# A change to a kernel

A Trainium2 kernel in raw Bass. Each change is traced through the code before it is run; then its result is given, and at the end why.

## The inputs

From the reference program:

~~~python
D_MODEL = 2048
BATCH = 1
SEQ = 1024
DEPTH = 1
CHUNK = 64
EPS = 1e-6
NEG_INF = -1e30
A_HEADS = 6
A_DK = 128
A_DV = 128
A_QF = A_HEADS * A_DK
A_WIDTH = A_HEADS * A_DV
B_HEADS = 5
B_DH = 128
B_WIDTH = B_HEADS * B_DH
B_PREV_CHUNKS = 8
B_BAND = B_PREV_CHUNKS + 1
REL_CLIP = 128
C_HEADS = 5
C_DK = 64
C_DV = 128
C_QK = C_HEADS * C_DK
C_WIDTH = C_HEADS * C_DV
ROPE_BASE = 10000.0
D_MIX = A_WIDTH + B_WIDTH + C_WIDTH
SPLIT_SIZES = (A_QF, A_QF, A_WIDTH, A_WIDTH,
               B_WIDTH, B_WIDTH, B_WIDTH, B_WIDTH,
               C_QK, C_QK, C_WIDTH, C_WIDTH)
D_IN = 2 * A_QF + 2 * A_WIDTH + 4 * B_WIDTH + 2 * C_QK + 2 * C_WIDTH
kernel_name = "hybrid_hgrn2_bandattn_retention"
_drawn_inputs = setup_inputs
def setup_inputs(seed: int = 0) -> dict:
    key = jax.random.key(seed)
    ks = jax.random.split(key, 8)
    x = jax.random.normal(ks[0], (BATCH, SEQ, D_MODEL), jnp.float32)
    w_in = jax.random.normal(ks[1], (DEPTH, D_MODEL, D_IN), jnp.float32) * D_MODEL ** -0.5
    norm_gain = 1.0 + 0.05 * jax.random.normal(ks[2], (DEPTH, D_MODEL), jnp.float32)
    lb_logits = 0.5 * jax.random.normal(ks[3], (DEPTH, A_QF), jnp.float32)
    hgrn_norm_gain = 1.0 + 0.05 * jax.random.normal(ks[4], (DEPTH, A_DV), jnp.float32)
    rel_bias = 0.1 * jax.random.normal(ks[5], (DEPTH, B_HEADS, 2 * REL_CLIP + 1), jnp.float32)
    w_out = jax.random.normal(ks[6], (DEPTH, D_MIX, D_MODEL), jnp.float32) * D_MIX ** -0.5
    final_gain = 1.0 + 0.05 * jax.random.normal(ks[7], (D_MODEL,), jnp.float32)
    return {"x": x, "w_in": w_in, "norm_gain": norm_gain, "lb_logits": lb_logits,
            "hgrn_norm_gain": hgrn_norm_gain, "rel_bias": rel_bias, "w_out": w_out,
            "final_gain": final_gain}
def setup_inputs(seed=0):
    import zlib
    import numpy as np
    out = dict(_drawn_inputs(seed))
    spreads = {}
    factors = {'hgrn_norm_gain': 3.414, 'rel_bias': 29.628}
    for name, (base, spread) in spreads.items():
        noise = np.random.default_rng([zlib.crc32(name.encode()), seed]).standard_normal(out[name].shape)
        drawn = base * np.exp(spread * noise) if base else spread * noise
        out[name] = __import__('jax').numpy.asarray(drawn.astype(out[name].dtype))
    for name, factor in factors.items():
        out[name] = (out[name] * factor).astype(out[name].dtype)
    return out
~~~

## The kernel

This version passes the check below. Parts that the changes do not touch are left out, as marked.

~~~python
from contextlib import ExitStack
import numpy as np
import concourse.bass as bass
from concourse import mybir
F32 = mybir.dt.float32
F32R = mybir.dt.float32r
I8 = mybir.dt.int8
ALU = mybir.AluOpType
ACT = mybir.ActivationFunctionType
AX_X = mybir.AxisListType.X
P = 128
D_MODEL, SEQ = 2048, 1024
KB = D_MODEL // P
GRAN = 4
NG = KB // GRAN
BLK = SEQ // P
HALF = 512
EPS = 1e-6
NEG_INF = -1e30
SAFE = 40.0
A_HEADS, A_DK = 6, 128
B_HEADS, B_DH, B_BAND = 5, 128, 5
C_HEADS, C_DK = 5, 64
# ... lines 24 to 27 left out
TB = 4 * A_HEADS
TC = TB + 4 * B_HEADS
TO = TC + 3 * C_HEADS
IN_PAIRS = 15
IN_TILES = 2 * IN_PAIRS
IN_STEPS = 7 * IN_PAIRS
IN_GRANULES = 2 * IN_STEPS
IN_RAWS = 6
STD = TO - IN_TILES
DIRECT = TO - 3
# ... lines 38 to 43 stand in the diff
B11, B12, B21, B22 = (0, 0), (0, 1), (1, 0), (1, 1)
C11, C12, C21, C22 = (0, 0), (0, 1), (1, 0), (1, 1)
PRODUCTS = [
# ... lines 47 to 55 left out
IN_PRODUCTS = [M2, M5, M1, M6, M7, M3, M4]
STEPS = PAIRS * len(PRODUCTS)
OPEN = 4
# ... lines 59 to 71 stand in the diff
M0_C, M1_C = M0_B + B_HEADS * B_M0, M1_B + B_HEADS * B_M1
PARTS_C = A_HEADS * A_PARTS
M0_O = M0_C + C_HEADS * C_M0
# ... lines 75 to 86 stand in the diff
    cos = np.tile(np.cos(ang).astype(np.float32).T, (4, 1))
    sin = np.tile(np.sin(ang).astype(np.float32).T, (4, 1))
    dec = np.zeros((C_HEADS, P, 2 * P + 2), np.float32)
    for h in range(C_HEADS):
        lg = np.log1p(-np.exp2(-5.0 - h))
        rel = t[None, :] - t[:, None]
        dec[h, :, 0:P] = np.where(rel >= 0, np.exp(lg * np.maximum(rel, 0)), 0.0)
# ... lines 94 to 102 stand in the diff
    with ExitStack() as ctx:
        def sb(name, shape, dt=F32):
            return ctx.enter_context(nc.sbuf_tensor(name, shape, dt))
        def sem(name):
            return ctx.enter_context(nc.semaphore(name))
# ... lines 108 to 112 left out
        at = next_at()
# ... lines 114 to 124 left out
        arena = sb("arena", [P, 16, SEQ])
# ... lines 126 to 131 left out
        ident = sb("ident", [P, P])
        ones = sb("ones", [P, P], F32R)
        part_at = next_at()
        part_hi = sb("part_hi", [P, HALF], F32R)
        part_lo = sb("part_lo", [P, HALF], F32R)
        stage = sb("stage", [P, SEQ])
        x_even = over("x_even", [P, SEQ], part_at)
# ... lines 139 to 145 stand in the diff
        lb_all = sb("lb_all", [P, 4, A_HEADS])
        lb_now = sb("lb_now", [P, 4, 1])
        end_dec = sb("end_dec", [P, BLK])
        row_max = sb("row_max", [P, 2, 1])
        row_sum = sb("row_sum", [P, 2, 1])
        row_inv = sb("row_inv", [P, 2, 1])
        wait_pad = sb("wait_pad", [P, 3])
# ... lines 153 to 155 left out
        def arr(n):
            return arena[:, n, :]
        ones_f32 = stage[:, 0:P]
        def blocks(n):
            return arena[:, n, :].rearrange("p (c t) -> p c t", c=BLK)
        T2, GATE, VT, V, Y, ST, KDT, QE = range(8)
        K, LV1, LV0, B, T3, T1, Q, SC = range(8, 16)
# ... lines 163 to 177 stand in the diff
            return P if p + 1 >= B_BAND else 0
        def in_raw_buf(m):
# ... lines 180 to 197 left out
        mix = [ctx.enter_context(nc.psum_tensor(f"mix{n}", [P, SEQ], F32)) for n in range(2)]
        def bank(s):
            return prj[(s // 2) % 2][:, half(s % 2)]
        def mixb(n):
            return mix[n][:, :].rearrange("p (c t) -> p c t", c=BLK)
        const_in = sem("const_in")
# ... lines 204 to 208 left out
        z0_in = sem("z0_in")
        z1_in = sem("z1_in")
        z2_in = sem("z2_in")
        z3_in = sem("z3_in")
# ... lines 213 to 221 left out
        in_comb_lo = sem("in_comb_lo")
# ... lines 223 to 233 left out
        filled = [sem("mix0_filled"), sem("mix1_filled")]
        drained = [sem("mix0_drained"), sem("mix1_drained")]
# ... lines 236 to 241 left out
        masks_ready = sem("masks_ready")
# ... lines 243 to 249 left out
        silu_done = sem("silu_done")
        z_clamped = sem("z_clamped")
        z_exp = sem("z_exp")
        z_log = sem("z_log")
        z_sig = sem("z_sig")
        z_loglb = sem("z_loglb")
# ... lines 256 to 276 stand in the diff
        first_part_used = sem("first_part_used")
        osq_ready = sem("osq_ready")
# ... lines 279 to 336 left out
        IN_COMBS = HK * (len(IN_PRODUCTS) - 1)
# ... lines 338 to 413 left out
        def _(sp):
# ... lines 415 to 453 left out
            def store_tile(g):
                sp.wait_ge(tile_evicted, g - IN_TILES + 1)
                sp.dma_start(z_dram[g], stage[:]).then_inc(z_stored, 16)
            sp.dma_start(gain_sb[:], gain).then_inc(gain_in, 16)
# ... lines 458 to 468 left out
            sp.dma_start(ident[:], ident_d).then_inc(const_in, 16)
            sp.dma_start(fgain_sb[:], fgain).then_inc(const_in, 16)
            sp.dma_start(hgain_sb[:], hgain).then_inc(const_in, 16)
            sp.dma_start(lb_all[:, 3, :], lbl).then_inc(const_in, 16)
# ... lines 473 to 483 left out
            for st in range(OPEN, IN_STEPS):
# ... lines 485 to 488 left out
                for idx in comb_at.get(st, ()):
                    load_in_comb(idx)
# ... lines 491 to 497 stand in the diff
            late = [k for k, sp_of in enumerate(spills) if sp_of[0] + 6 >= IN_STEPS]
            def store_two(v):
                for k in late:
# ... lines 501 to 527 left out
            def load_raw(n):
                j, p = divmod(n // 2, PAIRS)
                for m, ab in zip(raw_of[n], PRODUCTS[j][0]):
                    if m >= RAWS:
                        sp.wait_ge(w_split, W0 + raw_granule[m - RAWS] + 1)
                    sp.dma_start(raw_buf(m), wo[p, ab, n % 2]).then_inc(raw_in[m % RAWS], 16)
# ... lines 534 to 625 left out
        def _(pe):
            def nothing():
                pass
            def in_product(n, rows):
# ... lines 630 to 633 left out
                for i in rows:
                    pe.wait_ge(in_comb_lo, HK * j + (i + 1 if j == 0 else HK))
# ... lines 636 to 662 left out
                        stages[k // 2]()
            def fill(n, before):
# ... lines 665 to 671 stand in the diff
                    last = nc.tensor.transpose(mixb(n)[:, c, :], blocks(src)[:, c, :], ident[:])
                last.then_inc(filled[n], 1)
            def a_vtr(u):
                return transposes(0, VT, z2_in, 16 * (u + 1), A_M0 * u + 4)
            def part_sums(out, use):
                pe.wait_ge(parts_split, use + 1)
                nc.tensor.matmul(out, ones[:], part_hi[:], start=True, stop=False)
                return nc.tensor.matmul(out, ones[:], part_lo[:], start=False, stop=True)
            def a_diag(u):
                def stage():
                    pe.wait_ge(rstd_ready, 3)
                    pe.wait_ge(k_ready, u + 1)
                    pe.wait_ge(silu_done, 2 * u + 1)
                    fill(1, A_M1 * u)
                    for c in range(BLK):
                        for at in range(0, P, ROWS):
                            last = nc.tensor.matmul(mixb(1)[at:at + ROWS, c, at:at + ROWS],
                                                    blocks(K)[:, c, at:at + ROWS], blocks(Q)[:, c, at:at + ROWS],
# ... lines 690 to 725 stand in the diff
                def stage():
                    pe.wait_ge(drained[1], A_M1 * u + 5)
                    pe.wait_ge(drained[0], A_M0 * u + 5)
                    for c in range(BLK - 1):
                        last = nc.tensor.matmul(mixb(1)[:, c, :], blocks(KDT)[:, c, :],
                                                blocks(V)[:, c, :], start=True, stop=True)
                    last.then_inc(filled[1], 1)
                return stage
# ... lines 734 to 740 stand in the diff
                                                blocks(SC)[:, c, :], start=True, stop=(c == 0))
                        if c > 0:
                            last = nc.tensor.matmul(mixb(0)[:, c, :], blocks(ST)[:, c, :],
                                                    blocks(QE)[:, c, :], start=False, stop=True)
                    last.then_inc(filled[0], 1)
                return stage
            def sum_squares(n, use, half, before):
                def stage():
                    cols = slice(half * HALF, half * HALF + HALF)
                    if half == 0:
                        fill(n, before)
                    last = part_sums(mix[n][:, cols], use + half)
# ... lines 753 to 759 stand in the diff
                nk = max(2, min(p + 1, B_BAND))
                first, out_at = max(p, nk - 1) + 1 - nk, score_at(p)
# ... lines 762 to 768 left out
                last.then_inc(filled[0], 1)
            def b_ptr(i, p):
# ... lines 771 to 775 left out
                last.then_inc(filled[1], 1)
            def b_pv(i, p):
# ... lines 778 to 783 left out
                last.then_inc(filled[1], 1)
            def b_visit(i, n):
                def stage():
                    if 2 <= n <= BLK or n == BLK + 2:
                        b_pv(i, min(n, BLK + 1) - 2)
                    if n < BLK:
                        b_scores(i, n)
                    if 1 <= n < BLK or n == BLK + 1:
                        b_ptr(i, min(n, BLK) - 1)
# ... lines 793 to 799 left out
            def c_scores(i):
                def stage():
                    pe.wait_ge(c_k, i + 1)
                    pe.wait_ge(c_rot, i + 1)
                    fill(1, M1_C + C_M1 * i + 1)
                    for c in range(BLK):
                        last = nc.tensor.matmul(mixb(1)[:, c, :], blocks(CK)[:, c, :],
                                                blocks(CQK)[:, c, :], start=True, stop=True)
                    last.then_inc(filled[1], 1)
                return stage
            def c_state(i):
                def stage():
                    pe.wait_ge(drained[1], M1_C + C_M1 * i + 1)
                    fill(0, M0_C + C_M0 * i + 1)
                    kt = arena[:, CKT, 0:BLK * C_DK].rearrange("p (c k) -> p c k", c=BLK)
                    for c in range(BLK - 1):
                        last = nc.tensor.matmul(mixb(0)[0:C_DK, c, :], kt[:, c, :],
                                                blocks(V)[:, c, :], start=True, stop=True)
                    last.then_inc(filled[0], 1)
                return stage
            def c_out(i):
                def stage():
                    pe.wait_ge(drained[0], M0_C + C_M0 * i + 2)
                    pe.wait_ge(c_qd, i + 1)
                    fill(1, M1_C + C_M1 * i + 2)
                    for c in range(BLK):
                        last = nc.tensor.matmul(mixb(1)[:, c, :], blocks(V)[:, c, :],
                                                blocks(CSC)[:, c, :], start=True, stop=(c == 0))
                        if c > 0:
                            last = nc.tensor.matmul(mixb(1)[:, c, :], blocks(CST)[:, c, :],
                                                    blocks(CQD)[:, c, :], start=False, stop=True)
                    last.then_inc(filled[1], 1)
# ... lines 832 to 850 left out
            def put(slot, *parts):
                before = stages[slot]
                def stage():
                    before()
                    for part in parts:
                        part()
                stages[slot] = stage
# ... lines 858 to 870 stand in the diff
                put(b + 22, a_ss(u, 0))
                put(b + 24 if u < A_HEADS - 1 else b + 23, a_ss(u, 1))
# ... lines 873 to 889 left out
            for g in range(IN_TILES, TO):
                first = 2 * NG * (g - IN_TILES)
# ... lines 892 to 927 left out
        def _(act):
            def nothing():
                pass
            def exp(out, src, **kw):
                return nc.scalar.activation(out, src, ACT.Exp, **kw)
# ... lines 933 to 939 left out
            def sigmoid_exp(m, at=T2):
                act.wait_ge(silu_clamped, m + 1)
                exp(arr(at), arr(at), scale=-1.0).then_inc(silu_exp, 1)
            def sigmoid_ln(m, at=T2):
                act.wait_ge(silu_exp, m + 1)
                ln(arr(at), arr(at), bias=1.0).then_inc(silu_log, 1)
            def sigmoid_inv(m, at=T2):
                act.wait_ge(silu_log, m + 1)
                exp(arr(at), arr(at), scale=-1.0).then_inc(silu_sig, 1)
            def sigmoid(m, at=T2):
                sigmoid_exp(m, at)
                sigmoid_ln(m, at)
                sigmoid_inv(m, at)
# ... lines 953 to 955 left out
            def part_high(src):
                nc.scalar.activation(part_hi[:], src, ACT.Copy).then_inc(parts_hi, 1)
# ... lines 958 to 960 left out
            def store_y(u):
                act.wait_ge(y_ready, u + 1)
                act.dma_start(y_dram[u], arr(Y)).then_inc(y_stored, 16)
# ... lines 964 to 1026 left out
            def load_z(t, dst, arrived):
                z_ready(t)
                act.dma_start(arr(dst), z_dram[t]).then_inc(arrived, 16)
            pe_slot = {"next": IN_TILES}
            def evict_until(slot):
                while pe_slot["next"] < DIRECT and 2 * NG * (pe_slot["next"] - IN_TILES + 1) <= slot:
                    g = pe_slot["next"]
                    pe_slot["next"] += 1
                    act.wait_ge(w_used, std_used(g))
                    if g > IN_TILES:
                        act.wait_ge(z_stored, 16 * (g - IN_TILES))
                    nc.scalar.activation(stage[:], prj[std_pair(g)][:], ACT.Copy).then_inc(tile_evicted, 1)
            def a_z_first(u):
                act.wait_ge(z_clamped, u + 1)
                exp(arr(LV1), arr(LV1), scale=-1.0).then_inc(z_exp, 1)
                act.wait_ge(z_exp, u + 1)
                if u == 0:
                    act.wait_ge(y_stored, 16)
# ... lines 1045 to 1064 stand in the diff
            first_hi_of(1)
            first_hi_of(2)
            in_w_high(1)
# ... lines 1068 to 1075 left out
            for v in range(IN_STEPS):
# ... lines 1077 to 1083 left out
                if v == 3 * IN_PAIRS:
                    in_rms(1, 1)
                if v == 4 * IN_PAIRS:
# ... lines 1087 to 1093 stand in the diff
                    exp(lb_all[:, 0, :], lb_all[:, 0, :]).then_inc(lb_exp, 1)
                    act.wait_ge(rel_wide, 2)
# ... lines 1096 to 1098 left out
                if v == 6 * IN_PAIRS + 7:
                    a_z_first(0)
                if v == 6 * IN_PAIRS + 8:
# ... lines 1102 to 1158 stand in the diff
            def norm_first(n_o, o_fills, gate, m):
                act.wait_ge(silu_done, gate)
                act.wait_ge(filled[n_o], o_fills)
                nc.scalar.activation(arr(T2), mix[n_o][:], ACT.Square).then_inc(osq_ready, 1)
# ... lines 1163 to 1167 left out
            def norm_ln(n_ss, ss_fills, stored):
                act.wait_ge(filled[n_ss], ss_fills)
                act.wait_ge(y_stored, stored)
                act.wait_ge(ones_ready, 2)
                ln(arr(Y), mix[n_ss][:], scale=1.0 / P, bias=eps_sb[:, 0:1]).then_inc(drained[n_ss], 1)
            def norm_exp(n_ss, ss_fills):
                act.wait_ge(drained[n_ss], ss_fills)
                exp(arr(Y), arr(Y), scale=-0.5).then_inc(orms_ready, 1)
# ... lines 1176 to 1188 left out
            def b_unit(i):
# ... lines 1190 to 1196 left out
                if last:
                    act.dma_start(dec, dec_d[0]).then_inc(cdec_in, 16)
# ... lines 1199 to 1245 left out
            def c_unit(i):
                b, m, late = C_AT[i], 2 * A_HEADS + B_HEADS + i, i == C_HEADS - 2
# ... lines 1248 to 1368 left out
        def _(dve):
            def nothing():
                pass
            tt = nc.vector.tensor_tensor
            ts = nc.vector.tensor_scalar
# ... lines 1374 to 1451 left out
            def in_accumulate(st):
                j, p = divmod(st, IN_PAIRS)
                dve.wait_ge(w_used, in_used(st))
                if j > 0:
                    dve.wait_ge(in_acc_done, st - IN_PAIRS + 1)
# ... lines 1457 to 1464 left out
            def in_scale(k):
# ... lines 1466 to 1472 left out
                tt(out, out, by, ALU.mult).then_inc(in_scaled, 1)
            def h_low(s):
                k = H_ROWS[s]
                dve.wait_ge(h_hi, s + 1)
# ... lines 1477 to 1485 stand in the diff
                                      relrow[:, REL - 1:REL].to_broadcast([B_HEADS, BAND + P - REL + 2])
                                      ).then_inc(rel_wide, 1)
            def bounds():
# ... lines 1489 to 1491 left out
                tt(lb_all[:, 2, :], lb_all[:, 0, :], lb_all[:, 1, :], ALU.mult).then_inc(start_dve, 1)
                dve.wait_ge(start_dve, 3)
                tt(lb_all[:, 0, :], lb_all[:, 2, :], lb_all[:, 2, :], ALU.subtract).then_inc(start_dve, 1)
                dve.wait_ge(start_dve, 4)
                ts(lb_all[:, 1, :], lb_all[:, 0, :], -1.0, 1.0, ALU.mult, ALU.add).then_inc(start_dve, 1)
# ... lines 1497 to 1546 stand in the diff
                            row = early + size * odd
                            last = nc.vector.tensor_copy(blocks(SC)[early:early + size, odd::2, late:late + size],
                                                         mixb(m)[row:row + size, odd::2, late:late + size])
# ... lines 1550 to 1563 stand in the diff
                dve.wait_ge(z_loglb, u + 1)
                dve.wait_ge(z_under, u + 1)
                dve.wait_ge(lb_copied, u + 1)
                stt(out=arr(LV0), in0=arr(LV0), scalar=lb_now[:, 2, :], in1=arr(B), op0=ALU.mult,
                    op1=ALU.add).then_inc(z_sum, 1)
                dve.wait_ge(z_log, u + 1)
                dve.wait_ge(z_sum, u + 1)
                tt(arr(LV0), arr(LV0), arr(T3), ALU.subtract).then_inc(logf_ready, 1)
            def a_key(u):
# ... lines 1573 to 1614 stand in the diff
                tt(blocks(SC), mixb(1), ident[:, None, :].to_broadcast([P, BLK, P]),
                   ALU.mult).then_inc(drained[1], 1)
# ... lines 1617 to 1645 stand in the diff
            def rms_y(u, m, n, scale):
                dve.wait_ge(orms_ready, m + 1)
                stt(out=arr(Y), in0=mix[n][:], scalar=scale, in1=arr(Y), op0=ALU.mult,
                    op1=ALU.mult).then_inc(drained[n], 1)
            def gate_y(gate, n, o_drain):
                dve.wait_ge(drained[n], o_drain)
                dve.wait_ge(silu_done, gate)
                tt(arr(Y), arr(Y), arr(GATE), ALU.mult).then_inc(y_ready, 1)
# ... lines 1654 to 1668 left out
            for v in range(IN_STEPS):
# ... lines 1670 to 1683 left out
                    for q in range(3 * v - 3, min(3 * v, HK)):
                        in_add_square(q)
# ... lines 1686 to 1692 stand in the diff
                        in_scale(k)
                if v in h_at:
# ... lines 1695 to 1697 left out
                    a_head(0)
                if v == 6 * IN_PAIRS + 9:
# ... lines 1700 to 1713 stand in the diff
                a_unit(u)
            def b_block(i, p):
                nk = min(p + 1, B_BAND)
                w, m = nk * P, p % 2
                dve.wait_ge(filled[0], M0_B + B_M0 * i + 2 + p)
                if p >= 2:
                    dve.wait_ge(filled[1], M1_B + B_M1 * i + 2 * p - 3)
                stt(out=arr(BP[m])[:, 0:w], in0=mix[0][:, score_at(p):score_at(p) + w], scalar=B_DH ** -0.5,
                    in1=bias[:, 0:w][:, ::-1], op0=ALU.mult, op1=ALU.add).then_inc(drained[0], 1)
                dve.wait_ge(drained[0], M0_B + B_M0 * i + 2 + p)
# ... lines 1724 to 1728 left out
                ts(arr(BP[m])[:, 0:w], arr(BP[m])[:, 0:w], row_inv[:, m, :], None,
                   ALU.mult).then_inc(p_ready, 1)
            def b_out(i, p):
                if p == 0:
                    dve.wait_ge(y_stored, 16 * (B0 + i) + 16)
                dve.wait_ge(filled[1], M1_B + B_M1 * i + 2 * p + 2)
                nc.vector.tensor_copy(blocks(Y)[:, p, :], mixb(1)[:, 5, :]).then_inc(drained[1], 1)
            def b_qk(i):
                landed(TB + 4 * i, BQ, z0_in, A_HEADS + i + 1).then_inc(bq_ready, 1)
                landed(TB + 4 * i + 1, BK, z3_in, i + 1).then_inc(bq_ready, 1)
            def b_low(i):
                for n, (lo, hi) in enumerate(((BQ, BQH), (BK, BKH))):
                    dve.wait_ge(bq_high, 2 * i + n + 1)
                    tt(arena_r[:, lo, :], arr(lo), arena_r[:, hi, :].bitcast(F32), ALU.subtract).then_inc(bq_low, 1)
# ... lines 1743 to 1746 left out
            def b_unit(i):
                last = i == B_HEADS - 1
                dve.wait_ge(bias_ready, 2 * i + 2)
                for n in range(BLK + 2):
                    if n == BLK + 1:
                        if last:
                            landed(TC, CQK, z0_in, A_HEADS + B_HEADS + 1).then_inc(cq_ready, 1)
# ... lines 1754 to 1823 left out
            def c_unit(i):
                g, m, late = TC + 3 * i, 2 * A_HEADS + B_HEADS + i, i == C_HEADS - 2
# ... lines 1826 to 1911 left out
            def add_square(q):
# ... lines 1913 to 1916 left out
                cols = half(c[1])
# ... lines 1918 to 1948 left out
def layouts(x, w_in, norm_gain, lb_logits, hgrn_norm_gain, rel_bias, w_out, final_gain):
    sizes = [A_HEADS * A_DK] * 4 + [B_HEADS * B_DH] * 4 + [C_HEADS * C_DK] * 2 + [C_HEADS * P] * 2
    at = np.concatenate([[0], np.cumsum(sizes)])
    aq, af, ai, ag, bq, bk, bv, bg, cq, ck, cv, cg = [int(n) for n in at[:-1]]
    cols = []
# ... lines 1954 to 1960 left out
    cols = np.concatenate(cols)
# ... lines 1962 to 1980 left out
    out = nc.dram_tensor("outT", (KB, P, SEQ), F32, kind="ExternalOutput").ap()
# ... lines 1982 to 1985 left out
~~~

## The check

Each version is built for the chip and then run in the instruction-level simulator with its race detector on. The run must end, and the outputs must be finite and agree with the reference within bounds. A version can fail by a data race, a semaphore race, a deadlock, NaN or inf, wrong values, a read of memory that it has not written, or a refusal by the build. The simulator fills memory that was never written with NaN and refuses most reads of bytes that still belong to an earlier tile. The race detector takes semaphore waits and drains, with what follows from them, as order. Queue order serves between TensorE's matmuls and transposes, except in the row-tile case below; on another engine it does not order a compute instruction's write after an earlier compute instruction's read, whatever the distance. It also counts as data races, when nothing orders them, two engines on one PSUM bank and 32-partition quadrant, reads included; two matmuls from different row tiles of one tiling mode into one bank and quadrant; and two Pool instructions in which different Q7 cores both read or both write the same 16 partitions, the cores being counted from each operand's start partition. A wait on an engine's compute instruction covers its earlier compute instructions. Most reads of SBUF or PSUM bytes last written under another tensor's name are refused, padding included.

## Change 1, to the kernel above

~~~diff
--- before.py
+++ after.py
@@ -38,6 +38,7 @@
 W0 = IN_GRANULES + NG * STD
 A_FROM, A_EACH, B_FROM, B_EACH = -4, 20, 121, 12
 A_LATE = 2
+LEVEL_AT = [8, 9, 11, 12, 13, 15, 16]
 C_AT = [183, 192, 201, 210]
 PAIRS, HK = D_MODEL // P // 2, KB // 2
 A11, A12, A21, A22 = range(4)
@@ -59,13 +60,13 @@
 GRANULES = 2 * STEPS
 RAWS = 8
 YSLOTS = 4
-LEVELS = [64, 32, 16, 8, 4, 2, 1]
+LEVELS = [1, 2, 4, 8, 16, 32, 64]
 NL = len(LEVELS)
-NM = NL - 1
-WIDE = 2
+SMALL = 5
 ROWS = 32
+OPERANDS = NL + 1
 A_M0, A_M1 = 6, 7
-A_PARTS = 3
+A_PARTS = 2
 B_M0, B_M1 = 1 + BLK, 2 * BLK
 C_M0, C_M1 = 3, 3
 M0_B, M1_B = A_HEADS * A_M0, A_HEADS * A_M1
@@ -75,12 +76,10 @@
 def shape_tables():
     t = np.arange(P)
     ident = np.eye(P, dtype=np.float32)
-    level = np.zeros((P, NL - WIDE, P), np.float32)
-    for n, size in enumerate(LEVELS[WIDE:]):
+    level = np.zeros((P, SMALL, P), np.float32)
+    for n, size in enumerate(LEVELS[0:SMALL]):
         same = (t[:, None] // (2 * size)) == (t[None, :] // (2 * size))
         level[:, n] = same & ((t[:, None] // size) % 2 == 0) & ((t[None, :] // size) % 2 == 1)
-    start = np.ones((P, HALF), np.float32)
-    start[:, ::P] = 0
     half = C_DK // 2
     freq = np.float32(10000.0) ** (-np.linspace(0.0, 1.0, half, dtype=np.float32))
     ang = np.arange(SEQ, dtype=np.float32)[:, None] * freq[None, :].astype(np.float32)
@@ -94,9 +93,9 @@
         dec[h, :, P:2 * P] = np.exp(lg * (t + 1.0))[None, :]
         dec[h, :, 2 * P] = np.exp(lg * (P - 1 - t))
         dec[h, :, 2 * P + 1] = np.exp(lg * P)
-    return {"ident": ident, "level": level, "start": start,
+    return {"ident": ident, "level": level,
             "rot": np.stack([cos, sin]), "dec": dec}
-def build(nc, xT, wi, w, wo, gain, lbl, hgain, relb, fgain, ident_d, level_d, start_d, rot_d, dec_d, outT):
+def build(nc, xT, wi, w, wo, gain, lbl, hgain, relb, fgain, ident_d, level_d, rot_d, dec_d, outT):
     y_dram = nc.dram_tensor("y_scratch", (UNITS, P, SEQ), F32, kind="Internal").ap()
     z_dram = nc.dram_tensor("z_scratch", (TO, P, SEQ), F32, kind="Internal").ap()
     rel_dram = nc.dram_tensor("rel_scratch", (B_HEADS, BAND + P), F32, kind="Internal").ap()
@@ -139,7 +138,7 @@
         x_entry = [x_even, stage]
         in_raws = [over(f"in_raw{m}", [P, HALF], (at + 15 * row, at + 31 * row, rstd_at)[m // 2] + m % 2 * row // 2)
                    for m in range(IN_RAWS)]
-        level = sb("level", [P, NL - WIDE, P], I8)
+        level = sb("level", [P, SMALL, P], I8)
         gain_sb = sb("gain_sb", [P, KB])
         fgain_sb = sb("fgain_sb", [P, KB])
         hgain_sb = sb("hgain_sb", [P, 1])
@@ -163,15 +162,12 @@
         BQ, BK, BP0, BP1, BT0, BT1, BIAS = Q, K, B, LV0, LV1, SC, ST
         BQH, BKH = T3, KDT
         CQK, CK, CQD, CSC, CST, CKT, CCOS, CSIN, CDEC = Q, K, B, LV0, LV1, SC, ST, KDT, QE
-        level_f32 = arena[:, SC, 0:(NL - WIDE) * P].rearrange("p (l t) -> p l t", l=NL - WIDE)
-        start_f32 = arena[:, Q, 0:HALF]
+        level_f32 = arena[:, SC, 0:SMALL * P].rearrange("p (l t) -> p l t", l=SMALL)
         relrow = arena[0:B_HEADS, Q, HALF:HALF + REL]
         rel_wide_row = arena[0:B_HEADS, T3, 0:BAND + P]
-        LV = [LV0, LV1]
         bias = arena[:, BIAS, 0:BAND]
         BP, BT = [BP0, BP1], [BT0, BT1]
         dec = arena[:, CDEC, 0:2 * P + 2]
-        scan_mask = sb("scan_mask", [P, HALF], I8)
         def half(n):
             return slice(n * HALF, n * HALF + HALF)
         def score_at(p):
@@ -256,21 +252,11 @@
         z_under = sem("z_under")
         z_sum = sem("z_sum")
         logf_ready = sem("logf_ready")
-        b_ready = sem("b_ready")
         k_ready = sem("k_ready")
         lb_copied = sem("lb_copied")
-        near_diff = sem("near_diff")
-        near_exp = sem("near_exp")
-        near_prod = sem("near_prod")
-        lv_diff = sem("lv_diff")
-        lv_exp = sem("lv_exp")
+        f_ready = sem("f_ready")
+        total_ready = sem("total_ready")
         lv_ready = sem("lv_ready")
-        qe_exp = sem("qe_exp")
-        qe_ready = sem("qe_ready")
-        kd_diff = sem("kd_diff")
-        kd_exp = sem("kd_exp")
-        kd_ready = sem("kd_ready")
-        end_ready = sem("end_ready")
         state_ready = sem("state_ready")
         parts_hi = sem("parts_hi")
         parts_split = sem("parts_split")
@@ -491,7 +477,6 @@
                 if st == 6 * IN_PAIRS + 6:
                     sp.wait_ge(w_used, 2 * 6 * IN_PAIRS)
                     sp.dma_start(level_f32, level_d).then_inc(const_in, 16)
-                    sp.dma_start(start_f32, start_d).then_inc(const_in, 16)
                     sp.dma_start(relrow, relb).then_inc(const_in, 16)
                 if st in x_at:
                     load_x(x_at[st])
@@ -665,7 +650,7 @@
                 if not (isinstance(before, int) and before == 0):
                     pe.wait_ge(drained[n], before)
             def transposes(n, src, wait, value, before):
-                pe.wait_ge(const_in, 112)
+                pe.wait_ge(const_in, 96)
                 pe.wait_ge(wait, value)
                 fill(n, before)
                 for c in range(BLK):
@@ -690,36 +675,31 @@
                                                     start=True, stop=True)
                     last.then_inc(filled[1], 1)
                 return stage
-            def a_near(u):
-                def stage():
-                    fill(0, A_M0 * u + 3)
-                    part_sums(mix[0][:, 0:HALF], A_PARTS * u).then_inc(filled[0], 1)
-                return stage
             def a_level(u, n):
                 def stage():
                     m = n % 2
-                    pe.wait_ge(lv_ready, 2 * (NM * u + n + 1))
+                    pe.wait_ge(lv_ready, OPERANDS * u + n + 1)
                     fill(m, (A_M0 * u + n // 2) if m == 0 else (A_M1 * u + 1 + n // 2))
                     size = LEVELS[n]
                     for c in range(BLK):
-                        if n < WIDE:
+                        if n >= SMALL:
                             for early in range(0, P, 2 * size):
                                 late = early + size
                                 out_row = early + size * (c % 2)
                                 last = nc.tensor.matmul(
                                     mixb(m)[out_row:out_row + size, c, late:late + size],
-                                    blocks(LV[n % 2])[:, c, early:early + size],
-                                    blocks(LV[n % 2])[:, c, late:late + size], start=True, stop=True)
+                                    blocks(K)[:, c, early:early + size],
+                                    blocks(QE)[:, c, late:late + size], start=True, stop=True)
                         else:
                             for at in range(0, P, ROWS):
-                                part = blocks(LV[n % 2])[:, c, at:at + ROWS]
-                                last = nc.tensor.matmul(mixb(m)[at:at + ROWS, c, at:at + ROWS], part, part,
-                                                        start=True, stop=True)
+                                last = nc.tensor.matmul(mixb(m)[at:at + ROWS, c, at:at + ROWS],
+                                                        blocks(K)[:, c, at:at + ROWS],
+                                                        blocks(QE)[:, c, at:at + ROWS], start=True, stop=True)
                     last.then_inc(filled[m], 1)
                 return stage
             def a_kdtr(u):
                 def stage():
-                    transposes(1, T3, kd_ready, u + 1, A_M1 * u + 4)
+                    transposes(1, K, lv_ready, OPERANDS * (u + 1), A_M1 * u + 4)
                     a_vtr(u)
                 return stage
             def a_state(u):
@@ -734,7 +714,7 @@
             def a_out(u):
                 def stage():
                     pe.wait_ge(drained[1], A_M1 * u + 6)
-                    pe.wait_ge(qe_ready, u + 1)
+                    pe.wait_ge(lv_ready, OPERANDS * (u + 1))
                     fill(0, A_M0 * u + 5)
                     for c in range(BLK):
                         last = nc.tensor.matmul(mixb(0)[:, c, :], blocks(V)[:, c, :],
@@ -753,7 +733,7 @@
                     last.then_inc(first_part_used if half == 0 else filled[n], 1)
                 return stage
             def a_ss(u, half):
-                return sum_squares(1, A_PARTS * u + 1, half, A_M1 * u + 6)
+                return sum_squares(1, A_PARTS * u, half, A_M1 * u + 6)
             def b_scores(i, p):
                 pe.wait_ge(bq_low, 2 * i + 2)
                 fill(0, M0_B + B_M0 * i + 1 + p)
@@ -858,13 +838,8 @@
             for u in range(A_HEADS):
                 b = A_FROM + A_EACH * u + (A_LATE if u == 0 else 0)
                 put(b + 7, a_diag(u))
-                put(b + 8, a_level(u, 0))
-                put(b + 9, a_level(u, 1))
-                put(b + 11, a_level(u, 2))
-                put(b + 12, a_level(u, 3))
-                put(b + 13, a_level(u, 4))
-                put(b + 15, a_level(u, 5))
-                put(b + 16, a_near(u))
+                for n, at in enumerate(LEVEL_AT):
+                    put(b + at, a_level(u, n))
                 put(b + 17, a_kdtr(u))
                 put(b + 18, a_state(u))
                 put(b + 20, a_out(u))
@@ -1045,20 +1020,13 @@
                 ln(arr(T3), arr(LV1), bias=1.0).then_inc(z_log, 1)
             def a_z_second(u):
                 act.wait_ge(lb_copied, u + 1)
+                act.wait_ge(z_under, u + 1)
                 ln(arr(B), arr(LV1), scale=lb_now[:, 0, :], bias=1.0).then_inc(z_loglb, 1)
-                act.wait_ge(z_under, u + 1)
                 act.wait_ge(z_log, u + 1)
                 exp(arr(K), arr(T3), scale=-1.0).then_inc(z_sig, 1)
-            def kd_exp_of(u):
-                act.wait_ge(kd_diff, u + 1)
-                exp(arr(T3), arr(T3)).then_inc(kd_exp, 1)
-            def qe_exp_of(u):
-                act.wait_ge(b_ready, 2 * u + 2)
-                exp(arr(QE), arr(B)).then_inc(qe_exp, 1)
-                exp(end_dec[:, :], blocks(B)[:, :, P - 1]).then_inc(end_ready, 1)
-            def lv_exp_of(u, n):
-                act.wait_ge(lv_diff, 2 * (NM * u + n + 1))
-                exp(arr(LV[n % 2]), arr(LV[n % 2])).then_inc(lv_exp, 1)
+            def a_forget(u):
+                act.wait_ge(logf_ready, u + 1)
+                exp(arr(LV0), arr(LV0)).then_inc(f_ready, 1)
             act.wait_ge(gain_in, 16)
             first_hi_of(0)
             in_w_high(0)
@@ -1087,7 +1055,7 @@
                     in_rms(0, 2)
                 if v == 6 * IN_PAIRS + 4:
                     act.wait_ge(w_used, 2 * 6 * IN_PAIRS)
-                    load_z(0, K, z0_in)
+                    load_z(0, B, z0_in)
                     load_z(1, T1, z1_in)
                 if v == 6 * IN_PAIRS + 5:
                     act.wait_ge(start_dve, 1)
@@ -1102,57 +1070,47 @@
                     a_z_second(0)
                 if v == 6 * IN_PAIRS + 9:
                     sigmoid(0, Q)
-                if v == 6 * IN_PAIRS + 13:
-                    kd_exp_of(0)
-                    lv_exp_of(0, 0)
-            act.wait_ge(in_comb_lo, HK + IN_COMBS)
-            lv_exp_of(0, 1)
+                if v == 6 * IN_PAIRS + 10:
+                    a_forget(0)
             h_high(12)
             act.wait_ge(w_used, IN_GRANULES)
             load_z(2, VT, z2_in)
-            qe_exp_of(0)
             h_high(13)
             def a_unit(u):
                 b = A_FROM + A_EACH * u
                 if u > 0:
                     a_z_first(u)
                     a_z_second(u)
-                    sigmoid(2 * u, Q)
+                    sigmoid_exp(2 * u, Q)
+                    a_forget(u)
+                    sigmoid_ln(2 * u, Q)
+                    sigmoid_inv(2 * u, Q)
                     norm_first(0, A_M0 * u, 2 * u, u - 1)
-                    kd_exp_of(u)
-                    qe_exp_of(u)
-                    lv_exp_of(u, 0)
                     norm_second(u)
                     norm_ln(1, A_M1 * u, 16 * u)
                     norm_exp(1, A_M1 * u)
                     evict_until(b + 4)
                 act.wait_ge(silu_done, 2 * u + 1)
                 load_z(4 * u + 3, T1, z1_in)
-                if u > 0:
-                    lv_exp_of(u, 1)
+                if u < A_HEADS - 1:
+                    act.wait_ge(z_sum, u + 1)
+                    load_z(4 * u + 4, B, z0_in)
                 if u == 0:
                     h_high(14)
                     h_high(15)
-                evict_until(b + 6)
-                for n in range(2, NM):
-                    lv_exp_of(u, n)
-                    evict_until(b + (8, 9, 11, 12)[n - 2])
-                    if n == 2 and u > 0:
-                        store_y(u - 1)
+                evict_until(b + 8)
+                if u > 0:
+                    store_y(u - 1)
+                evict_until(b + 12)
                 sigmoid(2 * u + 1)
-                act.wait_ge(near_diff, u + 1)
-                exp(arr(LV0)[:, 0:HALF], arr(LV0)[:, 0:HALF]).then_inc(near_exp, 1)
-                act.wait_ge(near_prod, 2 * u + 2)
-                act.wait_ge(filled[1], A_M1 * u + 1)
-                part_high(arr(LV0)[:, 0:HALF])
-                load_z(4 * u + 4, K if u < A_HEADS - 1 else BQ, z0_in)
-                if u == A_HEADS - 1:
-                    load_z(TB + 1, BK, z3_in)
                 act.wait_ge(silu_done, 2 * u + 2)
                 load_z(4 * u + 5 if u < A_HEADS - 1 else TB + 3, T1, z1_in)
                 evict_until(b + 13)
                 act.wait_ge(filled[1], A_M1 * u + 5)
                 nc.scalar.activation(arr(KDT), mix[1][:], ACT.Copy).then_inc(drained[1], 1)
+                if u == A_HEADS - 1:
+                    load_z(TB, BQ, z0_in)
+                    load_z(TB + 1, BK, z3_in)
                 copy_v(A_M0 * u + 5)
                 evict_until(b + 17)
                 load_z(4 * u + 6, VT, z2_in)
@@ -1477,9 +1435,8 @@
                 stt(out=mv_lo[:, k, :], in0=x_row(k), scalar=gain_sb[:, k:k + 1],
                     in1=mv_hi[:, k, :].bitcast(F32), op0=ALU.mult, op1=ALU.subtract).then_inc(h_lo, 1)
             def tables():
-                dve.wait_ge(const_in, 112)
+                dve.wait_ge(const_in, 96)
                 nc.vector.tensor_copy(level[:], level_f32).then_inc(masks_ready, 1)
-                nc.vector.tensor_copy(scan_mask[:], start_f32).then_inc(masks_ready, 1)
                 tt(lb_all[:, 0, :], lb_all[:, 3, :], lb_all[:, 3, :], ALU.subtract).then_inc(start_dve, 1)
                 nc.vector.tensor_copy(rel_wide_row[:, 0:REL - 2], relrow[:, 1:REL - 1]).then_inc(rel_wide, 1)
                 nc.vector.tensor_copy(rel_wide_row[:, REL - 2:BAND + P],
@@ -1497,50 +1454,46 @@
                 ts(lb_all[:, 2, :], lb_all[:, 0, :], 0.0, None, ALU.is_equal).then_inc(start_dve, 1)
             def lv_view(n, size):
                 return arr(n).rearrange("p (a h t) -> p a h t", h=2, t=size)
-            def lv_diff_of(u, n):
-                size = LEVELS[n]
-                if n >= 2:
-                    m = n % 2
-                    dve.wait_ge(filled[m], (A_M0 * u + n // 2) if m == 0 else (A_M1 * u + 1 + n // 2))
-                b, lv = lv_view(B, size), lv_view(LV[n % 2], size)
-                ref = b[:, :, 0, size - 1:size].to_broadcast([P, SEQ // (2 * size), size])
-                tt(lv[:, :, 1, :], b[:, :, 1, :], ref, ALU.subtract).then_inc(lv_diff, 1)
-                tt(lv[:, :, 0, :], ref, b[:, :, 0, :], ALU.subtract).then_inc(lv_diff, 1)
-            def lv_mult(u, n):
-                size = LEVELS[n]
-                lv = lv_view(LV[n % 2], size)
+            def total_at(n):
+                return 0 if n == 1 else SEQ - (SEQ >> (n - 1))
+            def totals(n):
+                if n == 0:
+                    return arr(LV0)
+                if n == NL:
+                    return end_dec[:, :]
+                return arr(LV1)[:, total_at(n):total_at(n) + (SEQ >> n)]
+            def total_of(u, n):
+                if n == 1:
+                    dve.wait_ge(f_ready, u + 1)
+                    dve.wait_ge(k_ready, u + 1)
+                else:
+                    dve.wait_ge(total_ready, NL * u + n - 1)
+                halves = totals(n - 1).rearrange("p (a h) -> p a h", h=2)
+                tt(totals(n), halves[:, :, 0], halves[:, :, 1], ALU.mult).then_inc(total_ready, 1)
+            def lv_first(u):
+                dve.wait_ge(f_ready, u + 1)
                 dve.wait_ge(silu_done, 2 * u + 1)
-                dve.wait_ge(lv_exp, NM * u + n + 1)
-                tt(lv[:, :, 1, :], lv[:, :, 1, :], lv_view(Q, size)[:, :, 1, :],
+                if u > 0:
+                    dve.wait_ge(filled[0], A_M0 * u)
+                tt(arr(QE), arr(Q), arr(LV0), ALU.mult).then_inc(lv_ready, 1)
+            def lv_next(u, n):
+                m, size = n % 2, LEVELS[n]
+                dve.wait_ge(filled[m], (A_M0 * u + 1 + n // 2) if m == 0 else (A_M1 * u + 2 + n // 2))
+                dve.wait_ge(total_ready, NL * u + max(n, 1))
+                q, k = lv_view(QE, size), lv_view(K, size)
+                total = totals(n).rearrange("p (a h) -> p a h", h=2)
+                across = [P, SEQ // (2 * size), size]
+                tt(q[:, :, 1, :], q[:, :, 1, :], total[:, :, 0:1].to_broadcast(across), ALU.mult)
+                tt(k[:, :, 0, :], k[:, :, 0, :], total[:, :, 1:2].to_broadcast(across),
                    ALU.mult).then_inc(lv_ready, 1)
-                tt(lv[:, :, 0, :], lv[:, :, 0, :], lv_view(K, size)[:, :, 0, :],
-                   ALU.mult).then_inc(lv_ready, 1)
-            def near_diff_of(u):
-                dve.wait_ge(filled[0], A_M0 * u + 3)
-                b = lv_view(B, 1)
-                tt(arr(LV0)[:, 0:HALF], b[:, :, 1, 0], b[:, :, 0, 0], ALU.subtract).then_inc(near_diff, 1)
-            def near_mult(u):
-                dve.wait_ge(near_exp, u + 1)
-                near = arr(LV0)[:, 0:HALF]
-                tt(near, near, lv_view(Q, 1)[:, :, 1, 0], ALU.mult).then_inc(near_prod, 1)
-                dve.wait_ge(near_prod, 2 * u + 1)
-                tt(near, near, lv_view(K, 1)[:, :, 0, 0], ALU.mult).then_inc(near_prod, 1)
             def part_low(src, use):
                 dve.wait_ge(parts_hi, use + 1)
                 tt(part_lo[:], src, part_hi[:].bitcast(F32), ALU.subtract).then_inc(parts_split, 1)
-            def near_drain(u):
-                dve.wait_ge(filled[0], A_M0 * u + 4)
-                dve.wait_ge(drained[1], A_M1 * u + 4)
-                nc.vector.memset(wait_pad[:, 0:1], 0.0)
-                odd = blocks(SC).rearrange("p c (t two) -> p c t two", two=2)[:, :, :, 1]
-                mask = level[:, NM - WIDE:NM - WIDE + 1, 1::2].to_broadcast([P, BLK, P // 2])
-                nc.vector.copy_predicated(odd, mask, mix[0][:, 0:HALF].rearrange(
-                    "p (c t) -> p c t", c=BLK)).then_inc(drained[0], 1)
             def lv_drain(u, n):
                 m, size = n % 2, LEVELS[n]
                 dve.wait_ge(filled[m], (A_M0 * u + 1 + n // 2) if m == 0 else (A_M1 * u + 2 + n // 2))
                 dve.wait_ge(drained[1 - m], (A_M1 * u + 1 + n // 2) if m == 0 else (A_M0 * u + 1 + n // 2))
-                if n < WIDE:
+                if n >= SMALL:
                     for early in range(0, P, 2 * size):
                         late = early + size
                         for odd in range(2):
@@ -1550,14 +1503,16 @@
                     last.then_inc(drained[m], 1)
                     return
                 nc.vector.memset(wait_pad[:, 0:1], 0.0)
-                mask = level[:, n - WIDE:n - WIDE + 1, :].to_broadcast([P, BLK, P])
+                mask = level[:, n:n + 1, :].to_broadcast([P, BLK, P])
                 nc.vector.copy_predicated(blocks(SC), mask, mixb(m)).then_inc(drained[m], 1)
             def a_head(u):
                 nc.vector.tensor_copy(lb_now[:], lb_all[:, :, u:u + 1]).then_inc(lb_copied, 1)
+                if u > 0:
+                    dve.wait_ge(lv_ready, OPERANDS * u)
                 dve.wait_ge(z0_in, 16 * (u + 1))
-                ts(arr(LV1), arr(K), -SAFE, None, ALU.max).then_inc(z_clamped, 1)
+                ts(arr(LV1), arr(B), -SAFE, None, ALU.max).then_inc(z_clamped, 1)
                 dve.wait_ge(z_clamped, u + 1)
-                ts(arr(LV0), arr(K), SAFE, 0.0, ALU.add, ALU.min).then_inc(z_under, 1)
+                ts(arr(LV0), arr(B), SAFE, 0.0, ALU.add, ALU.min).then_inc(z_under, 1)
                 dve.wait_ge(z1_in, 16 * (2 * u + 1))
                 silu_clamp(2 * u, Q)
             def a_logf(u):
@@ -1573,42 +1528,22 @@
                 dve.wait_ge(z_sig, u + 1)
                 stt(out=arr(K), in0=arr(LV1), scalar=lb_now[:, 1, :], in1=arr(K), op0=ALU.mult,
                     op1=ALU.mult).then_inc(k_ready, 1)
-            def a_scan(u):
-                dve.wait_ge(logf_ready, u + 1)
-                for half in range(2):
-                    cols = slice(half * HALF, half * HALF + HALF)
-                    nc.vector.tensor_tensor_scan(arr(B)[:, cols], scan_mask[:], arr(LV0)[:, cols], 0.0,
-                                                 ALU.mult, ALU.add).then_inc(b_ready, 1)
-            def kd_diff_of(u):
-                dve.wait_ge(b_ready, 2 * u + 2)
-                dve.wait_ge(k_ready, u + 1)
-                ends = blocks(B)[:, :, P - 1:P].to_broadcast([P, BLK, P])
-                tt(blocks(T3), ends, blocks(B), ALU.subtract).then_inc(kd_diff, 1)
             def a_query(u):
                 silu_finish(2 * u, Q, A_DK ** -0.5, Q)
-            def kd_mult(u):
-                dve.wait_ge(kd_exp, u + 1)
-                tt(arr(T3), arr(T3), arr(K), ALU.mult).then_inc(kd_ready, 1)
-            def qe_mult(u):
-                dve.wait_ge(silu_done, 2 * u + 1)
-                dve.wait_ge(qe_exp, u + 1)
-                tt(arr(QE), arr(QE), arr(Q), ALU.mult).then_inc(qe_ready, 1)
             def a_unit(u):
                 if u > 0:
                     a_logf(u)
                     a_key(u)
-                    a_scan(u)
-                    kd_diff_of(u)
                     part_low(arr(T2)[:, 0:HALF], A_PARTS * u - 2)
-                    lv_diff_of(u, 0)
+                    total_of(u, 1)
                     a_query(u)
                     part_low(arr(T2)[:, HALF:SEQ], A_PARTS * u - 1)
-                    lv_diff_of(u, 1)
-                    qe_mult(u)
-                    kd_mult(u)
-                    lv_mult(u, 0)
+                    total_of(u, 2)
+                lv_first(u)
+                if u > 0:
+                    for n in range(3, NL + 1):
+                        total_of(u, n)
                     a_finish_out(u - 1)
-                lv_mult(u, 1)
                 dve.wait_ge(filled[1], A_M1 * u + 1)
                 if u > 0:
                     dve.wait_ge(filled[0], A_M0 * u)
@@ -1617,29 +1552,17 @@
                 if u == 0:
                     h_low(14)
                     h_low(15)
-                for n in range(NM):
-                    if n + 2 < NM:
-                        lv_diff_of(u, n + 2)
-                    if n == 4:
-                        near_diff_of(u)
+                for n in range(NL):
+                    lv_next(u, n)
                     lv_drain(u, n)
-                    if u == 0 and n == 0:
-                        kd_mult(u)
-                    if u == 0 and n == 1:
-                        qe_mult(u)
-                    if n == 3:
+                    if n == 2:
                         dve.wait_ge(z1_in, 16 * (2 * u + 2))
                         silu_clamp(2 * u + 1)
-                    if n + 2 < NM:
-                        lv_mult(u, n + 2)
                     if n == 4:
-                        near_mult(u)
                         silu_finish(2 * u + 1, GATE, 1.0)
-                        part_low(arr(LV0)[:, 0:HALF], A_PARTS * u)
-                near_drain(u)
                 if u < A_HEADS - 1:
                     a_head(u + 1)
-                dve.wait_ge(end_ready, u + 1)
+                dve.wait_ge(total_ready, NL * (u + 1))
                 states(u, 1, P, ST, A_M1 * u + 6, lambda c: end_dec[:, c:c + 1])
             def a_finish_out(u):
                 scale_y(u, u, 2 * u + 2, 0, A_M0 * u + 6, hgain_sb[:, 0:1])
@@ -1686,7 +1609,6 @@
                 if v == IN_STEPS - 1:
                     dve.wait_ge(w_split, IN_GRANULES)
                     nc.vector.tensor_copy(rstd[:], mix[1][:]).then_inc(rstd_ready, 1)
-                    lv_mult(0, 0)
                 in_accumulate(v)
                 for k, sp_of in enumerate(spills):
                     if sp_of[0] == v:
@@ -1700,14 +1622,12 @@
                     a_logf(0)
                 if v == 6 * IN_PAIRS + 10:
                     a_key(0)
-                if v == 6 * IN_PAIRS + 11:
-                    a_scan(0)
-                if v == 6 * IN_PAIRS + 12:
-                    kd_diff_of(0)
-                    lv_diff_of(0, 0)
+                if v in (6 * IN_PAIRS + 11, 6 * IN_PAIRS + 12):
+                    first = 4 * (v - 6 * IN_PAIRS - 11) + 1
+                    for n in range(first, min(first + 4, NL + 1)):
+                        total_of(0, n)
                 if v == 6 * IN_PAIRS + 13:
                     a_query(0)
-                    lv_diff_of(0, 1)
             h_low(12)
             h_low(13)
             for u in range(A_HEADS):
~~~

### Trace

1. Hunks in order.
- Constants: `LEVELS` runs 1 to 64, `SMALL = 5`, `OPERANDS = 8`, `A_PARTS = 2`, and `LEVEL_AT` is added.
- Tables: `level` is indexed from size 1. `start`, `scan_mask` and the `start_d` argument go.
- Semaphores: the near, diff, exp, qe, kd, end and `b_ready` ones go; `f_ready` and `total_ready` come.
- SP: one constant DMA fewer. The `const_in` waits become 96.
- PE: `a_near` goes. Levels read K and QE. `a_kdtr` reads K, and `a_out` waits `lv_ready`.
- ACT: z0 tiles land in B, `a_forget` is added, and the waits and evictions are regrouped.
- DVE: the scan and differences become `total_of`, `lv_first` and `lv_next`. `end_dec` is now a DVE product.

2. Does `const_in` still reach its waits? The printed increments are level, relrow, ident, fgain, hgain and lbl: six times 16 is 96, which matches both changed waits. `masks_ready` drops from two increments to one. Its waiters, if any, are in left-out lines, as is the caller that supplies `start_d`; no verdict can rest on them. The level mask keeps five planes: `n:n + 1` takes 0 to 4.

3. Is the arithmetic right? `lv_first` gives QE = q·f. Level 0 pairs K of an even row with QE of the next odd row: q_t f_t k_(t-1). `lv_next(0)` multiplies odd q by even f and even k by odd f. At n=3, size 8, `totals(3)` has 128 columns, so a=64, matching SEQ/16. At n=6, 16 columns give a=8. Offsets in LV1 are 0 (512 wide), 512 (256), 768 (128), ending with 992 (16). They do not overlap. `totals(7)` is `end_dec`, 8 wide. After n=6, K holds decay to the block end and QE decay from the block start, as the state and output matmuls need. Factors are at most 1, so nothing overflows.

4. Do the PSUM counts fit? Mix0 per unit: levels 0, 2, 4, 6, then V transpose, then output, six fills = `A_M0`. Mix1: diag, levels 1, 3, 5, K transpose, state, sum of squares, seven = `A_M1`. For n=6, PE waits `drained[0] >= 6u+3`, DVE waits `filled[0] >= 6u+4` and `drained[1] >= 7u+4`, all reached. `a_vtr` waits `6u+4` and the K transpose `7u+4`. While DVE drains one mix tensor, PE can only fill the other. Wide levels 5 and 6 keep sizes 32 and 64 on mix1 and mix0, with PE's `out_row` equal to DVE's `row`.

5. Do the in-place updates of K and QE race? PE level n waits `lv_ready >= 8u+n+1`, and `lv_next(n)` waits the fill of level n. That orders PE's reads before the writes and, through PE's own wait, DVE's previous writes too. The q multiply has no increment, but the k multiply after it does, and that covers it. Diag precedes level 0 on PE, so its K and Q reads are also covered. The last update makes `lv_ready` 8u+8, which `a_kdtr` and `a_out` wait for.

6. Can SC be disturbed by the new level order? Each `lv_drain` waits the opposite `drained` count: n=5 waits `drained[0] >= 6u+3`, the level 4 drain; n=6 waits the level 5 drain. The row copies within a level are disjoint. The SC rewrite at the next unit waits `filled[0] >= 6u`, after the output matmul's read.

7. Does `lv_first(0)` overwrite QE while the input projection still uses arena slot 7? It has no wait of its own on `w_used`. `h_low(13)` waits `h_hi >= 14`, though; ACT issues `h_high(13)` only after `act.wait_ge(w_used, IN_GRANULES)`. That wait carries over to DVE before `a_unit(0)`. For u>0 `filled[0] >= 6u` covers `a_out`'s QE read.

8. Is `end_dec` rewritten under its reader? `states(u-1)` reads it on DVE, where queue order does not serve a later write. `total_of(u, 7)` comes after `lv_first(u)`, whose `filled[0] >= 6u` means `a_out(u-1)` ran; that waited `drained[1] >= 7(u-1)+6`, the state drain. For u=0 there is no earlier read. Reads wait `total_ready >= 7(u+1)`.

9. LV1 and LV0: `total_of(u, 1)` writes LV1 after `k_ready`, so `a_key` is done; `z_sig` inside it covers ACT's reads. `a_head(u+1)` waits `lv_ready >= 8(u+1)` before overwriting both. For u=0, steps 11 and 12 issue totals 1 to 4 and 5 to 7, seven in all.

10. B: `a_head` reads B twice. ACT's `ln` into B waits `z_under`, which covers both reads. The next B load waits `z_sum >= u+1`, after DVE's last read. The first load, at step +4, keeps the same `w_used` wait as the T1 load; slot 11's occupant is in left-out lines. At u=5, Q and K load after `filled[1] >= 7u+5`, so the K transpose and all Q readers are past. `z0_in` sees six loads, then a seventh for BQ.

11. K for the next unit: ACT's `exp(arr(K), ...)` follows `filled[1] >= 7u+5` in the preceding `a_unit`, which closes it.

12. Do the square-sum parts line up? Unit u-1 uses 2u-2 and 2u-1, exactly DVE's two arguments. ACT's next high part follows `filled[0] >= 6u`, after PE's older part reads.

13. Can the queues lock? For u=1: ACT passes `a_z_second`, then `a_forget` needs DVE's `a_logf`, which needs only ACT work already issued. DVE then needs high parts, sigmoid and norm results, issued in that order. `evict_until(b + 12)` needs at most level 1, hence `lv_next(0)`, which needs no pending ACT work. `sigmoid(2u+1)` needs the clamp at n=2, whose T1 load came earlier, and GATE finishes at n=4. The last unit has the same order without a B load. In the input phase, `a_forget(0)` at +10 needs DVE's +9 step, the lag the old `kd_exp_of` had.

14. All new operands are float32 tensors in SBUF on DVE with matching broadcast shapes; matmuls use 32 to 128 columns and stay within a bank. The riskiest new access is the QE write in `lv_first(0)`, closed by `h_low(13)`'s wait through ACT. The printed lines show no fault; the remaining doubt lies in left-out waiters and slot use. The forecast is that the version passes.

Verdict before the run: it passes the check (chance of passing: 82 in 100).

### Result

The version passed the check. It also gave the right result on a Trainium2 chip.

## Why change 1 passed

A near version failed with a data race:

~~~text
RaceCondition: Single-core race (core 0)
WRITE(arena) without proper synchronization with prior op READ(arena) which is DVE instruction #607, but this WRITE is only synchronized with DVE instructions through #606.
[cut]
~~~

From that version to this one:

~~~diff
--- before.py
+++ after.py
@@ -1466,4 +1466,5 @@
                 if n == 1:
                     dve.wait_ge(f_ready, u + 1)
+                    dve.wait_ge(k_ready, u + 1)
                 else:
                     dve.wait_ge(total_ready, NL * u + n - 1)
~~~

The likeliest place to break was LV1, reused at once by the same engine. `a_key` reads it as `in0=arr(LV1)`; then `total_of(u, 1)` writes `totals(1)`, the first 512 columns of LV1, from LV0.

`f_ready` does not order that pair. ACT's `a_forget` waits only `logf_ready`, which the last subtract of `a_logf` raises, before `a_key`. The needed line is `dve.wait_ge(k_ready, u + 1)`: the `stt` of `a_key` raises `k_ready`, so its read is finished.

The near version lacked only this line. Its message reports an arena write against a read by DVE instruction #607, with DVE ordered only through #606. Likely #607 is the `stt` of `a_key` and the write is that of `total_of(u, 1)`. For u > 0 the `logf_ready` subtract comes directly before that `stt`, so it would be #606; for u = 0 `in_accumulate` stands between them, and #606 is then another instruction. The message names neither function nor unit.

The deciding rule comes from the check's text: on an engine other than TensorE, queue order does not order a compute instruction's write after an earlier compute instruction's read, whatever the distance. The Trainium skill's VectorE page says that a next op not held starts earlier than the pipeline flush, and its PSUM page calls the VectorE queue strict FIFO. Harm on a chip from the missing wait is not run.

ACT's own reads of LV1 are covered too: `a_key` waits `z_sig`, which follows both `ln` reads.

The trace in hindsight. The forecast was right. Step 9 decided it: "`total_of(u, 1)` writes LV1 after `k_ready`, so `a_key` is done" is the order that the near version lacked. Step 14 ranked the QE write of `lv_first(0)` as riskiest instead, and did not say that `f_ready` alone would miss the read.

Recounted: 6 × 16 = 96, six mix0 and seven mix1 fills, eight `lv_ready` and seven `total_ready` increments per unit all agree. One detail of step 13 is false: DVE needs the high part before the sigmoid result, but ACT does not issue them "in that order". It issues `sigmoid_ln` and `sigmoid_inv` before `norm_first`, whose Square makes the T2 data that the high parts split. This locks nothing, since the sigmoid calls wait only for the earlier clamp and for ACT's own work.

Steps 2 and 10 left the `masks_ready` waiters, the `start_d` caller and slot 11's occupant open; the pass settles these for this version in the simulator. Step 7 also rests on the body of `h_high`, which is left out.

To carry over. When a change makes a VectorE instruction overwrite a buffer that an earlier VectorE instruction reads, check that an explicit drain stands between them or that a waited semaphore is raised by, or follows from, that reader or a later VectorE compute instruction, not just one before it as `logf_ready` behind `f_ready` is here.
